# A change to a kernel

A Trainium2 kernel in Tile for eight cores. Each change is traced through the code before it is run; then its result is given, and at the end why.

## The inputs

From the reference program:

~~~python
D_MODEL = 2048
BATCH = 1
SEQ = 256
DEPTH = 1
D_MIX = D_MODEL
DA_WIDTH = D_MIX // 2
DA_HEADS = 8
DA_V_DIM = DA_WIDTH // DA_HEADS
DA_HEAD_DIM = DA_V_DIM // 2
HG_WIDTH = D_MIX - DA_WIDTH
HG_HEADS = 8
HG_V_DIM = HG_WIDTH // HG_HEADS
HG_K_DIM = 128
HG_KEY_WIDTH = HG_HEADS * HG_K_DIM
HG_CHUNK = 64
SPLIT_SIZES = (DA_WIDTH, DA_WIDTH, DA_WIDTH, HG_KEY_WIDTH, HG_KEY_WIDTH, HG_WIDTH, HG_WIDTH)
D_IN = sum(SPLIT_SIZES)
Q_BLOCK = 128
NUM_BUCKETS = 32
MAX_DISTANCE = 128
N_MEM = 256
MEM_HEADS = 4
MEM_HEAD_DIM = D_MODEL // MEM_HEADS
D_FF = 5632
CONV_WIDTH = 3
EPS = 1e-6
kernel_name = "hymba_diffattn_hgrn2_convffn_block"
_drawn_inputs = setup_float32
def setup_float32(seed: int = 0) -> dict:
    key = jax.random.key(0)
    ks = jax.random.split(key, 24)
    f32 = jnp.float32
    def nrm(k, shape, scale):
        return jax.random.normal(k, shape, f32) * scale
    def gain(k, shape):
        return 1.0 + 0.1 * jax.random.normal(k, shape, f32)
    L = DEPTH
    return {
        "x": nrm(ks[0], (BATCH, SEQ, D_MODEL), 1.0),
        "mem": nrm(ks[1], (BATCH, N_MEM, D_MODEL), 1.0),
        "w_in": nrm(ks[2], (L, D_MODEL, D_IN), D_MODEL ** -0.5),
        "w_out": nrm(ks[3], (L, D_MIX, D_MODEL), D_MIX ** -0.5),
        "norm_mix_w": gain(ks[4], (L, D_MODEL)),
        "lam_q1": nrm(ks[5], (L, DA_HEAD_DIM), 0.1),
        "lam_k1": nrm(ks[6], (L, DA_HEAD_DIM), 0.1),
        "lam_q2": nrm(ks[7], (L, DA_HEAD_DIM), 0.1),
        "lam_k2": nrm(ks[8], (L, DA_HEAD_DIM), 0.1),
        "da_subln_w": gain(ks[9], (L, DA_V_DIM)),
        "hg_lb_raw": nrm(ks[10], (L + 1, HG_KEY_WIDTH), 0.5),
        "hg_norm_w": gain(ks[11], (L, HG_V_DIM)),
        "rel_bias": nrm(ks[12], (NUM_BUCKETS, DA_HEADS), 0.5),
        "norm_mem_w": gain(ks[13], (L, D_MODEL)),
        "mem_kv_norm_w": gain(ks[14], (L, D_MODEL)),
        "w_mq": nrm(ks[15], (L, D_MODEL, D_MODEL), D_MODEL ** -0.5),
        "w_mkv": nrm(ks[16], (L, D_MODEL, 2 * D_MODEL), D_MODEL ** -0.5),
        "w_mo": nrm(ks[17], (L, D_MODEL, D_MODEL), D_MODEL ** -0.5),
        "norm_ffn_w": gain(ks[18], (L, D_MODEL)),
        "w_up": nrm(ks[19], (L, D_MODEL, 2 * D_FF), D_MODEL ** -0.5),
        "conv_w": nrm(ks[20], (L, CONV_WIDTH, 2 * D_FF), CONV_WIDTH ** -0.5),
        "conv_b": nrm(ks[21], (L, 2 * D_FF), 0.02),
        "w_down": nrm(ks[22], (L, D_FF, D_MODEL), D_FF ** -0.5),
        "final_norm_w": gain(ks[23], (D_MODEL,)),
    }
def setup_float32(seed=0):
    import zlib
    import numpy as np
    out = dict(_drawn_inputs(seed))
    spreads = {}
    factors = {'lam_q1': 33.6,
     'lam_k2': 2.791,
     'norm_mem_w': 5.917,
     'mem_kv_norm_w': 4.142,
     'conv_b': 13.361}
    for name, (base, spread) in spreads.items():
        noise = np.random.default_rng([zlib.crc32(name.encode()), seed]).standard_normal(out[name].shape)
        drawn = base * np.exp(spread * noise) if base else spread * noise
        out[name] = __import__('jax').numpy.asarray(drawn.astype(out[name].dtype))
    for name, factor in factors.items():
        out[name] = (out[name] * factor).astype(out[name].dtype)
    return out
def setup_inputs():
    return {k: jnp.asarray(v).astype(jnp.bfloat16) for k, v in setup_float32(0).items()}
~~~

## The kernel

This version passes the check below. Parts that the changes do not touch are left out, as marked.

~~~python
import math
import numpy as np
import concourse.bass as bass
from concourse import mybir
BF = mybir.dt.bfloat16
FH = mybir.dt.float16
F32 = mybir.dt.float32
I16 = mybir.dt.int8
ALU = mybir.AluOpType
ACTF = mybir.ActivationFunctionType
AX = mybir.AxisListType
GROUPS = [list(range(8))]
ALL8 = ("core_a", "core_b", "hbm")
D = 2048
EPS = 1e-6
NEG = -1e30
def input_shard_spec():
    return {
        "x": (None, None, ALL8),
        "w_in": (None, None, ALL8),
        "w_out": (None, None, ALL8),
        "w_mo": (None, None, ALL8),
        "w_down": (None, None, ALL8),
        "w_mq": (None, ALL8, None),
        "mem": (None, ALL8, None),
        "rel_bias": (None, ALL8),
        "hg_lb_raw": (None, ALL8),
    }
def t5_bucket_ranges():
    n = np.arange(0, 256)
    nf = np.maximum(n, 1).astype(np.float32)
    large = 16 + (np.log(nf / np.float32(16)) / np.float32(math.log(128 / 16)) * np.float32(16)).astype(np.int32)
    large = np.minimum(large, 31)
    b = np.where(n < 16, n, large)
    out = []
    for k in range(32):
        idx = np.nonzero(b == k)[0]
        if len(idx):
            out.append((k, int(idx[0]), int(idx[-1])))
    return out
def kernel(tc, ins, outs):
    nc = tc.nc
    V, S, P, T, SY = nc.vector, nc.scalar, nc.gpsimd, nc.tensor, nc.sync
    pid = SY.partition_id()
    pidT, pidV, pidS = T.partition_id(), V.partition_id(), S.partition_id()
    baseV = V.compute_val((8 - pidV) * 256)
    offV = [V.compute_val((baseV + i * 256) & 1792) for i in range(8)]
    offT = [T.compute_val((i + (pidT + (i + 1)) // 8) * 256) for i in range(7)]
    sb = tc.alloc_tile_pool(name="sb", bufs=1)
    wk = tc.alloc_tile_pool(name="wk", bufs=2)
    pp = tc.alloc_tile_pool(name="pp", bufs=6, space=bass.MemoryType.PSUM)
    pm = tc.alloc_tile_pool(name="pm", bufs=2, space=bass.MemoryType.PSUM)
    dr = tc.alloc_tile_pool(name="dr", bufs=1, space=bass.MemoryType.DRAM)
    def bank(name, dt=F32):
        return pp.tile([128, 512 if dt == F32 else 1024], dt, name=name, tag="b")
    def mbank(name, dt=F32):
        return pm.tile([128, 512 if dt == F32 else 1024], dt, name=name, tag="m")
    SYNC = mybir.DependencyInfo(mybir.DependencyClass.Sync, mybir.DependencyReason.DATA)
    class Ordered:
        def __enter__(self):
            self.g = tc.manual_schedule(engines={mybir.EngineType.DVE, mybir.EngineType.Activation})
            self.g.__enter__()
        def __exit__(self, *a):
            self.g.__exit__(*a)
    order_pe = tc.manual_schedule(engines={mybir.EngineType.PE, mybir.EngineType.SP})
    order_pe.__enter__()
    def ag(dst, src, stream, pat="R p f -> S p R f", rearrange=False):
        with tc.collective(replica_groups=GROUPS, shared_outs=[dst], sems=1, stream=stream) as cc:
            (recv,) = cc.sems
            kw = {"rearrange": pat} if rearrange else {"repeat": pat}
            inc = cc.remote_dma_broadcast_einops(dst, src, remote_sem=recv, **kw)
            cc.wait_inc(recv, inc, acquire=[dst])
    start = Ordered()
    start.__enter__()
    prA = sb.tile([16, 128], BF, name="prA")
    S.dma_start(out=prA[:], in_=ins["norm_mix_w"][0].rearrange("(k p) -> k p", p=128))
    S.preload_act_table_set("natural_log_exp_and_others")
    chain = []
    gates = {}
    def bulk(out, in_, lag=3, gate=None):
        d = SY.dma_start(out=out, in_=in_)
        if gate is not None:
            gates.setdefault(gate, []).append(d)
        if len(chain) >= lag:
            tc.add_manual_dep(d.ins, chain[-lag].ins.name, SYNC, reason="bounded number of bulk loads in flight")
        chain.append(d)
        return d
    ones_b = sb.tile([128, 128], BF, name="ones_b")
    V.memset(ones_b[:], 1.0)
    pw0 = bank("pw0")
    def raise_clock(*ns):
        for n in ns:
            T.matmul(
                pw0[:, 0 : n * 128].rearrange("p (a b) -> p a b", a=n),
                ones_b[:],
                ones_b[:].unsqueeze(1).broadcast_to([128, n, 128]),
                start=True,
                stop=True,
            )
    raise_clock(4, 4)
    T.matmul(pw0[:, 0:64], ones_b[:], ones_b[:, bass.ds(pidT * 8, 64)], start=True, stop=True)
    raise_clock(2)
    tabr = sb.tile([1, 32], BF, name="tabr")
    S.dma_start(out=tabr[:], in_=ins["rel_bias"].rearrange("b o -> o b"))
    prB = sb.tile([64, 128], BF, name="prB")
    V.memset(prB[:], 0.0)
    prC = sb.tile([32, 128], BF, name="prC")
    V.memset(prC[:], 0.0)
    lam_in = sb.tile([128, 4, 64], BF, name="lam_in")
    xr = sb.tile([128, 2, 256], BF, name="xr")
    fnw = sb.tile([128, 256], BF, name="fnw")
    toep = sb.tile([128, 256], BF, name="toep")
    vecd = dr.tile([1, 384], BF, name="vecd")
    rowB, cwr = {}, {}
    vec = sb.tile([1, 384], BF, name="vec", tag="Rv")
    V.memset(vec[:], NEG)
    V.memset(vec[0:1, bass.ds(pidV * 8, 8)], NEG)
    x_v = ins["x"][0].rearrange("(t p) n -> p t n", p=128)
    ks = [2 * r + kk for kk in range(2) for r in range(8)]
    w_in = sb.tile([128, 16, 896], BF, name="w_in", tag="R28")
    wi_v = ins["w_in"][0].rearrange("(k p) n -> p k n", p=128)
    jm = sb.tile([128, 2 * D], BF, name="jm", tag="R8d")
    mjk, min_ = jm[0:32, 0:D], jm[0:32, D : 2 * D]
    wkvq = sb.tile([128, 12288], BF, name="wkvq", tag="R24")
# ... lines 125 to 128 left out
    w_out = sb.tile([128, 16, 256], BF, name="w_out", tag="R8o")
    wo_v = ins["w_out"][0].rearrange("(k p) n -> p k n", p=128)
    w_mo = sb.tile([128, 16, 256], BF, name="w_mo", tag="R8m")
    wmo_v = ins["w_mo"][0].rearrange("(k p) n -> p k n", p=128)
    w_up = sb.tile([128, 16, 2, 704], BF, name="w_up")
    wu_v = ins["w_up"][0].rearrange("(k p) (s n) -> p k s n", p=128, s=2)
    SY.dma_start(out=xr[:], in_=x_v)
    small = [(prC[0:16], ins["mem_kv_norm_w"][0].rearrange("(k p) -> k p", p=128))]
    small.append((prC[16:17, :], ins["da_subln_w"][0:1]))
    small.append((prC[17:18, :], ins["hg_norm_w"][0:1]))
    small.append((prC[18:20, :], ins["hg_lb_raw"][0:2]))
    for i, nm in enumerate(("norm_mem_w", "norm_ffn_w")):
        small.append(
            (prC[20 + 2 * i : 22 + 2 * i, :], ins[nm][0:1, bass.ds(pid * 256, 256)].rearrange("o (t p) -> (o t) p", p=128))
        )
    for i, nm in enumerate(("lam_q1", "lam_q2", "lam_k1", "lam_k2")):
        small.append((lam_in[:, i, :], ins[nm][0:1].broadcast_to([128, 64])))
    cw_v = ins["conv_w"][0].rearrange("j (s n) -> j s n", s=2)
    cb_v = ins["conv_b"].rearrange("o (s n) -> o s n", s=2)
    for j in range(4):
        src = cw_v[j] if j < 3 else cb_v[0]
        rr = j * 10
        small.append(
            (
                prB[rr : rr + 10, :],
                src[:, bass.ds(pid * 704 + 64, 640)].rearrange("s (t p) -> s t p", p=128),
            )
        )
        for s in range(2):
            cwr[(j, s)] = 128 + rr + s * 5
        rr = 40 + j
        small.append((prB[rr : rr + 1, :].rearrange("o (s n) -> o s n", s=2), src[:, bass.ds(pid * 704, 64)].unsqueeze(0)))
        cwr[(j, "m")] = 128 + rr
    for k in range(16):
        d = SY.dma_start(out=w_in[:, k], in_=wi_v[:, ks[k]])
        if k == 2:
            gates["x"] = [d]
        if k == 3:
            SY.dma_start(out=min_, in_=ins["mem"][0])
        for o_, i_ in small[k : k + 1] if k < 10 else ():
            SY.dma_start(out=o_, in_=i_)
    idb = sb.tile([128, 128], BF, name="idb")
    V.memset(idb[:], 0.0)
    P.affine_select(
        out=idb[:], in_=idb[:], pattern=[[-1, 128]], compare_op=ALU.not_equal, fill=1.0, base=0, channel_multiplier=1
    )
    xT = sb.tile([128, 16, 256], BF, name="xT", tag="R8c")
    xTs = sb.tile([128, 2, 256], BF, name="xTs", tag="R8b")
    xsp = sb.tile([128, 2], F32, name="xsp")
    xsr = sb.tile([128, 8, 2], F32, name="xsr")
    xpt = [mbank("xpt", BF), mbank("xpt", BF)]
    for kk in range(2):
        for t in range(2):
            T.transpose(xpt[kk][:, t * 128 : t * 128 + 128], xr[:, t, kk * 128 : kk * 128 + 128], idb[:])
    pvpA = bank("pvpA", BF)
    T.transpose(pvpA[:, 0:16], prA[:], idb[0:16, 0:16])
    raise_clock(4, 4, 4, 4, 4)
    pvA = sb.tile([128, 16], F32, name="pvA")
    w_inh = w_in[:].bitcast(FH)
    def w_scale(k):
        V.tensor_scalar_mul(w_inh[:, k], w_in[:, k], pvA[:, ks[k] : ks[k] + 1])
    x_done = V.tensor_copy(xTs[:, 0], xpt[0][:, 0:256])
    ag(xT[:, 0:8], xTs[:, 0], "x0")
    for d in gates["x"]:
        tc.add_manual_dep(d.ins, x_done.ins.name, SYNC, reason="after the exchange of x")
    V.tensor_copy(pvA[:], pvpA[:, 0:16])
    w_scale(0)
    x_done = V.tensor_copy(xTs[:, 1], xpt[1][:, 0:256])
    ag(xT[:, 8:16], xTs[:, 1], "x1")
    for t in range(2):
        S.activation(jm[:, 0:256], xr[:, t], ACTF.Square, accum_out=xsp[:, t : t + 1])
    ag(xsr[:], xsp[:], "xs")
    for b, lo, hi in t5_bucket_ranges():
        n = hi - lo + 1
        d = P.tensor_copy(vec[0:1, 255 - hi : 255 - lo + 1], tabr[0:1, b : b + 1].broadcast_to([1, n]))
        tc.add_manual_dep(d.ins, x_done.ins.name, SYNC, reason="after the exchange of x")
    P.dma_start(out=vecd[:], in_=vec[:])
    exb = sb.tile([128, 128], BF, name="exb")
    d = P.memset(exb[:], 0.0)
    tc.add_manual_dep(d.ins, x_done.ins.name, SYNC, reason="after the exchange of x")
    P.affine_select(
        out=exb[:], in_=exb[:], pattern=[[1, 128]], compare_op=ALU.not_equal, fill=1.0, base=-127, channel_multiplier=1
    )
    for h in range(2):
        for t in range(2):
            bulk(wq[:, t, h * 1024 : h * 1024 + 1024], wq_v[:, t, h * 1024 : h * 1024 + 1024])
    for kq in range(4):
        bulk(
            wkv[:, 0, kq * 4 : kq * 4 + 4],
            wkv_v[:, 0, kq * 4 : kq * 4 + 4, bass.ds(pid * 256, 256)],
            gate="proj" if kq > 1 else None,
        )
    bulk(toep[:], bass.AP(vecd.tensor, vecd.offset, [[1, 128], [1, 256]]))
    for kq in range(4):
        bulk(wkv[:, 1, kq * 4 : kq * 4 + 4], wkv_v[:, 1, kq * 4 : kq * 4 + 4, bass.ds(pid * 256, 256)])
    late = small[10:]
    for kq in range(4):
        bulk(w_out[:, kq * 4 : kq * 4 + 4], wo_v[:, kq * 4 : kq * 4 + 4])
        SY.dma_start(out=late[kq][0], in_=late[kq][1])
    up_loads = [(448, 704, s, k0, 4) for s in range(2) for k0 in range(0, 16, 4)]
    up_loads += [(0, 448, s, k0, 2) for s in range(2) for k0 in range(0, 16, 2)]
    def load_up():
        up_gates = {1: "lg0", 3: "lg", 6: "p0", 8: "x2s", 10: "x2"}
        for i, (lo, hi, s, k0, nk_) in enumerate(up_loads):
            bulk(
                w_up[:, k0 : k0 + nk_, s, lo:hi],
                wu_v[:, k0 : k0 + nk_, s, bass.ds(pid * 704 + lo, hi - lo)],
                lag=3 if i < 8 else 6,
                gate=up_gates.get(i),
            )
    for kq in range(4):
        bulk(w_mo[:, kq * 4 : kq * 4 + 4], wmo_v[:, kq * 4 : kq * 4 + 4], gate={2: "mix0", 3: "mix"}.get(kq))
        SY.dma_start(out=late[4 + kq][0], in_=late[4 + kq][1])
    load_up()
    SY.dma_start(
        out=fnw[:],
        in_=ins["final_norm_w"].rearrange("(o n) -> o n", o=1)[:, bass.ds(pid * 256, 256)].broadcast_to([128, 256]),
    )
    idh = sb.tile([128, 128], FH, name="idh")
    V.tensor_copy(idh[:], idb[:])
    epsc = sb.tile([128, 1], F32, name="epsc")
    V.memset(epsc[:], EPS)
    mhalf = sb.tile([128, 1], F32, name="mhalf")
    V.memset(mhalf[:], -0.5)
    levels = [64, 32, 16, 8, 4, 2, 1]
    mats = sb.tile([128, 9, 128], BF, name="mats")
    d = S.copy(mats[:], ones_b[:].unsqueeze(1).broadcast_to([128, 9, 128]))
    tc.add_manual_dep(d.ins, x_done.ins.name, SYNC, reason="after the exchange of x")
    masks = {}
    for b in levels[3:]:
        masks[b] = sb.tile([128, 128], I16, name=f"mask{b}")
    def aff(ap, pattern, op, base, cm):
        P.affine_select(out=ap, in_=ap, pattern=pattern, compare_op=op, fill=0.0, base=base, channel_multiplier=cm)
    aff(mats[:, 0], [[-1, 128]], ALU.is_gt, 0, 1)
    aff(mats[:, 8], [[1, 128]], ALU.is_ge, 0, -1)
    for li, b in enumerate(levels):
        n = 64 // b
        mv = mats[:, li + 1].rearrange("p (n t b) -> p n t b", t=2, b=b)
        lo, hi = mv[:, :, 0], mv[:, :, 1]
        aff(lo, [[-2 * b, n], [-1, b]], ALU.is_gt, 0, 1)
# ... lines 269 to 271 left out
    mdiag = sb.tile([128, 128], I16, name="mdiag")
    V.tensor_copy(mdiag[:], idh[:])
    pvB = sb.tile([128, 64], F32, name="pvB")
    pvC = sb.tile([128, 32], F32, name="pvC")
    def load_pvB():
        pvpB = mbank("pvpB", BF)
        T.transpose(pvpB[:, 0:64], prB[:], idb[0:64, 0:64])
        V.tensor_copy(pvB[:], pvpB[:, 0:64])
    def load_pvC():
        pvpC = mbank("pvpC", BF)
        T.transpose(pvpC[:, 0:32], prC[:], idb[0:32, 0:32])
        V.tensor_copy(pvC[:], pvpC[:, 0:32])
    def col(i):
        return pvC[:, i : i + 1] if i < 128 else pvB[:, i - 128 : i - 127]
    def rstd_from(ss, n, name, act=False):
        r = wk.tile(list(ss.shape), F32, name=name, tag=name)
        V.tensor_scalar(r[:], ss, 1.0 / n, EPS, op0=ALU.mult, op1=ALU.add)
        if act:
            S.activation(r[:], r[:], ACTF.Ln)
            S.activation(r[:], r[:], ACTF.Exp, scale=-0.5)
        else:
            P.tensor_tensor(r[:], r[:], mhalf[:, 0:1].broadcast_to(list(ss.shape)), op=ALU.pow)
        return r
    def warm(n):
        pw = mbank("pw")
        for _ in range(n):
            T.matmul(pw[:], idb[:], mats[:, 0:4].rearrange("p a b -> p (a b)"), start=True, stop=True)
    snd = sb.tile([128, 2048], FH, name="snd", tag="R8a")
    pj = [bank(f"pj{i}") for i in range(4)]
    def proj(k):
        for i in range(7):
            T.matmul(
                pj[i // 2][:, (i % 2) * 256 : (i % 2) * 256 + 256],
                w_inh[:, k, i * 128 : i * 128 + 128],
                xT[:, k],
                start=(k == 0 and i % 2 == 0),
                stop=(k == 15),
                skip_group_check=True,
            )
    for k in range(3):
        if k:
            w_scale(k)
        proj(k)
    w_scale(3)
    for k in range(4, 10):
        w_scale(k)
    for k in range(3, 6):
        proj(k)
    load_pvC()
    nmr = sb.tile([128, 2], F32, name="nmr")
    V.tensor_scalar_mul(nmr[:], pvC[:, 20:22], 512.0**-0.5)
    mr = sb.tile([32, 1], F32, name="mr")
    S.activation(mjk, min_, ACTF.Square, accum_out=mr[:])
    S.activation(mr[:], mr[:], ACTF.Ln, scale=1.0 / D, bias=epsc[0:32])
    S.activation(mr[:], mr[:], ACTF.Exp, scale=-0.5)
    xss = sb.tile([128, 2], F32, name="xss")
    V.tensor_reduce(xss[:], xsr[:].rearrange("p r t -> p t r"), AX.X, ALU.add)
    S.activation(xss[:], xss[:], ACTF.Ln, scale=1.0 / D, bias=epsc[:])
    S.activation(xss[:], xss[:], ACTF.Exp, scale=-0.5)
    lb = sb.tile([128, 4], F32, name="lb")
    V.tensor_sub(lb[:, 0:1], col(19), col(18))
    S.activation(lb[:, 1:2], lb[:, 0:1], ACTF.Exp)
    w_scale(10)
    m16 = min_.bitcast(FH)
    V.tensor_scalar_mul(m16, min_, mr[:])
    lamt = sb.tile([128, 2, 64], F32, name="lamt")
    V.tensor_mul(lamt[:], lam_in[:, 0:2], lam_in[:, 2:4])
    lams = sb.tile([128, 4], F32, name="lams")
    V.tensor_reduce(lams[:, 0:2], lamt[:], AX.X, ALU.add)
    S.activation(lams[:, 0:2], lams[:, 0:2], ACTF.Exp)
    w_scale(11)
    for k in range(6, 10):
        proj(k)
# ... lines 345 to 347 left out
    mS = sb.tile([128, 16, 32], FH, name="mS", tag="Rv")
# ... lines 349 to 353 left out
    mT = sb.tile([128, 8, 16, 32], FH, name="mT", tag="R8b")
    ag(mT[:].rearrange("p r k n -> p r (k n)"), mS[:].rearrange("p k n -> p (k n)"), "mem")
    for b in levels[3:]:
        d = P.memset(masks[b][:], 0)
        tc.add_manual_dep(d.ins, mem_done.ins.name, SYNC, reason="after the exchange of the memory")
# ... lines 359 to 364 left out
    for k in range(12, 16):
        w_scale(k)
    def diag(r, name):
        dg = sb.tile([128, 2, 256], BF, name=name, tag="R1a")
        rh = sb.tile([128, 2], BF, name=name + "h")
        V.tensor_copy(rh[:], r[:])
        rl = sb.tile([128, 2], F32, name=name + "l")
        V.tensor_sub(rl[:], r[:], rh[:])
        for t in range(2):
            o = t * 128
            V.tensor_scalar_mul(dg[:, 0, o : o + 128], idh[:], r[:, t : t + 1])
            S.mul(dg[:, 1, o : o + 128], idh[:], rl[:, t : t + 1])
        return dg
    def rows(dst, dg):
        for i in range(2):
            T.matmul(dst, ones_b[:], dg[:, i], start=(i == 0), stop=(i == 1))
    xdg = diag(xss, "xdg")
    R1 = sb.tile([128, 256], F32, name="R1", tag="R1b")
    KO = 12
    for k in range(10, KO):
        proj(k)
    for ii in ((0, 1), (2, 3), (4, 5), (6,)):
        for i in ii:
            for k in range(KO, 16):
                T.matmul(
                    pj[i // 2][:, (i % 2) * 256 : (i % 2) * 256 + 256],
                    w_inh[:, k, i * 128 : i * 128 + 128],
                    xT[:, k],
                    start=False,
                    stop=(k == 15),
                    skip_group_check=True,
                )
            if i == 1:
                pR1 = mbank("pR1")
                rows(pR1[:, 0:256], xdg)
                V.tensor_copy(R1[:], pR1[:, 0:256])
                V.memset(snd[:, bass.ds(offV[7], 256)], 0.0)
        for i in ii:
            snd_done = V.tensor_mul(
                snd[:, bass.ds(offV[i], 256)], pj[i // 2][:, (i % 2) * 256 : (i % 2) * 256 + 256], R1[:]
            )
    wqT = sb.tile([128, 16, 256], BF, name="wqT", tag="R8c")
    for g in range(4):
        pt = (bank if g > 1 else mbank)("wqp", BF)
        for k in range(4):
            for t in range(2):
# ... lines 411 to 414 left out
                )
        (V.tensor_copy if g > 1 else S.copy)(wqT[:, g * 4 : g * 4 + 4].rearrange("p a b -> p (a b)"), pt[:])
    V.tensor_scalar_add(lb[:, 1:2], lb[:, 1:2], 1.0)
    V.reciprocal(lb[:, 2:3], lb[:, 1:2])
    V.tensor_scalar(lb[:, 3:4], lb[:, 2:3], -1.0, 1.0, op0=ALU.mult, op1=ALU.add)
    V.tensor_scalar_mul(lb[:, 0:1], lb[:, 3:4], -1.0)
    lbv, oml, noml = lb[:, 2:3], lb[:, 3:4], lb[:, 0:1]
    sub8 = sb.tile([128, 1], F32, name="sub8")
# ... lines 423 to 425 left out
    nlam = lams[:, 3:4]
    start.__exit__(None, None, None)
    rc = sb.tile([128, 2048], FH, name="rc", tag="R4")
    ag(
        rc[:].rearrange("p (r f) -> p r f", r=8),
        snd[:].rearrange("p (r f) -> p r f", r=8),
# ... lines 432 to 435 left out
    for d in gates["proj"]:
        tc.add_manual_dep(d.ins, snd_done.ins.name, SYNC, reason="after the exchange of the projection")
    heads = Ordered()
    heads.__enter__()
    kvs = sb.tile([128, 4, 256], FH, name="kvs", tag="R2")
    kvx = sb.tile([128, 5, 2048], FH, name="kvx", tag="R28")
# ... lines 442 to 444 left out
    Asb = sb.tile([128, 2, 1024], FH, name="Asb")
    def kv_send(s):
        ag(kva[:, s], kvs[:, 2 * s : 2 * s + 2].rearrange("p a b -> p (a b)"), f"kv{s}")
    def kv_proj(s):
        pk = mbank("pk")
        for k in range(16):
            for ct in range(2):
# ... lines 452 to 459 left out
                if ct == 1 and k == 15:
                    def out():
                        if s == 0:
                            S.copy(kvs[:, 0:2].rearrange("p a b -> p (a b)"), pk[:])
                            kv_send(0)
                        else:
                            held["v"] = vt = sb.tile([128, 512], FH, name="vt", tag="R1a")
                            V.tensor_copy(vt[:], pk[:])
                    pend.append(out)
                yield 1
    def mem_work():
        yield from kv_proj(0)
        yield from kv_proj(1)
        for dt in range(2):
            for hp in range(2):
                pa = (bank if dt else mbank)("pa")
                for hh in range(2):
                    h = hp * 2 + hh
                    for i in range(4):
# ... lines 479 to 486 left out
                        if hh == 1 and i == 3:
                            if hp:
                                pend.append(
                                    lambda dt=dt, pa=pa: S.mul(Asb[:, dt, 512:1024], pa[:], nmr[:, dt : dt + 1])
                                )
                            else:
                                pend.append(
                                    lambda dt=dt, pa=pa: V.tensor_scalar_mul(Asb[:, dt, 0:512], pa[:], nmr[:, dt : dt + 1])
# ... lines 495 to 497 left out
    def flush():
        while pend:
            pend.pop(0)()
    def fill(n):
        flush()
        for _ in range(n):
            if len(pend) > 1 or next(mw, 0) == 0:
                return
    pq, ph, pvi, pg = bank("pq"), bank("ph"), bank("pvi"), bank("pg")
    fill(12)
# ... lines 508 to 514 left out
    qz = sb.tile([128, 2, 256], FH, name="qz")
    d = P.memset(qz[:], 0.0)
    tc.add_manual_dep(d.ins, mem_done.ins.name, SYNC, reason="after the exchange of the memory")
    kT = sb.tile([128, 256], FH, name="kT")
    q16 = sb.tile([128, 256], FH, name="q16")
    vi = sb.tile([128, 2, 2, 128], FH, name="vi")
    def inv1pexp_a(src, name):
        e = wk.tile([128, 256], F32, name=name + "e", tag="f1k", bufs=5)
        S.activation(e[:], src, ACTF.Exp, scale=-1.0)
        return e
    def inv1pexp_b(e):
        V.tensor_scalar(e[:], e[:], 1.0, 1e18, op0=ALU.add, op1=ALU.min)
        S.activation(e[:], e[:], ACTF.Ln)
        S.activation(e[:], e[:], ACTF.Exp, scale=-1.0)
    fr = inv1pexp_a(ph[:, 256:512], "f")
    S.mul(qz[0:64, 0], pq[0:64, 0:256], 0.125)
    V.tensor_scalar(fr[:], fr[:], 1.0, 1e18, op0=ALU.add, op1=ALU.min)
    S.mul(qz[64:128, 1], pq[64:128, 0:256], 0.125)
    V.tensor_copy(kT[:], pq[:, 256:512])
# ... lines 534 to 536 left out
    lf = sb.tile([128, 256], FH, name="lf")
    S.activation(lf[:], fr[:], ACTF.Ln, scale=oml, bias=lbv)
    k16 = sb.tile([128, 256], FH, name="k16")
    P.tensor_scalar(k16[:], fr[:], noml, oml, op0=ALU.mult, op1=ALU.add)
    nk = [128, 256]
    lg = []
# ... lines 543 to 552 left out
    lft = sb.tile([128, 256], FH, name="lft")
    Ah = sb.tile([128, 3, 128], FH, name="Ah")
    d = P.memset(Ah[:], 0.0)
    tc.add_manual_dep(d.ins, mem_done.ins.name, SYNC, reason="after the exchange of the memory")
    def gram(dst, lhs, rhs):
        for blk in range(2):
            T.matmul(
                dst[:, blk * 128 : blk * 128 + 128],
                lhs[:, blk * 128 : blk * 128 + 128],
                rhs[:, blk * 128 : blk * 128 + 128],
                start=True,
                stop=True,
            )
    mx = sb.tile([128, 4], F32, name="mx")
    sm = sb.tile([128, 4], F32, name="sm")
    ex = sb.tile([128, 2, 2, 256], FH, name="ex")
    aa = sb.tile([128, 2, 256], FH, name="aa")
    aTs = sb.tile([128, 3, 128], FH, name="aTs")
    def soft_max(qb):
        n = nk[qb]
        V.tensor_reduce(
            mx[:, qb * 2 : qb * 2 + 2],
            lg[qb][:, 0 : 2 * n].rearrange("p (m n) -> p m n", m=2),
            AX.X,
            ALU.max,
            negate=True,
        )
    def soft_exp(qb):
        n = nk[qb]
        for m in range(2):
            i = qb * 2 + m
            S.activation(
                ex[:, qb, m, 0:n], lg[qb][:, m * n : m * n + n], ACTF.Exp, bias=mx[:, i : i + 1], accum_out=sm[:, i : i + 1]
            )
    def soft_b(qb):
        n = nk[qb]
        rs = wk.tile([128, 2], F32, name="rs", tag="rs")
        V.reciprocal(rs[:], sm[:, qb * 2 : qb * 2 + 2])
        r1 = wk.tile([128, 1], F32, name="r1", tag="r1")
        V.tensor_mul(r1[:], rs[:, 1:2], nlam)
        tmp = wk.tile([128, 256], F32, name="atmp", tag="f1k", bufs=5)
        V.tensor_scalar_mul(tmp[:, 0:n], ex[:, qb, 1, 0:n], r1[:])
        V.scalar_tensor_tensor(aa[:, qb, 0:n], ex[:, qb, 0, 0:n], rs[:, 0:1], tmp[:, 0:n], ALU.mult, ALU.add)
    lv = [128] + levels
    ees = []
    def decay(g):
        pdd = bank("pdd")
        pv4 = pdd[:].rearrange("p (l b t) -> p l b t", l=2, b=2)
        for blk in range(2):
            lw = lft[:, blk * 128 : blk * 128 + 128]
            if g == 0 and blk == 1:
                T.matmul(pv4[:, 0, 1], lw, mats[:, 8], start=True, stop=True)
                T.matmul(pv4[:, 1, 1], lw, mats[:, 1], start=True, stop=True)
            else:
                T.matmul(pv4[:, :, blk], lw, mats[:, 2 * g : 2 * g + 2], start=True, stop=True)
        ee = wk.tile([128, 2, 256], FH, name="ee", tag="h1k", bufs=5)
        S.activation(ee[:].rearrange("p a b -> p (a b)"), pdd[:], ACTF.Exp)
        ees.append(ee)
    kqa = sb.tile([128, 2, 256], FH, name="kqa", tag="R1a")
    kqb = sb.tile([128, 2, 256], FH, name="kqb", tag="R1b")
    kqc = sb.tile([128, 2, 2, 256], FH, name="kqc", tag="R2s")
    kqs, pls = {0: kqa, 1: kqb, 2: kqc[:, 0], 3: kqc[:, 1]}, {}
    def level_mul(g, eng):
        kqg = kqs[g]
        for l2 in range(2):
            b = lv[2 * g + l2]
            eev = ees[g][:, l2].rearrange("p (n t b) -> p n t b", t=2, b=b)
            kqv = kqg[:, l2].rearrange("p (n t b) -> p n t b", t=2, b=b)
            kv_ = k16[:].rearrange("p (n t b) -> p n t b", t=2, b=b)
            qv_ = q16[:].rearrange("p (n t b) -> p n t b", t=2, b=b)
            eng.tensor_mul(kqv[:, :, 0], kv_[:, :, 0], eev[:, :, 0])
            eng.tensor_mul(kqv[:, :, 1], qv_[:, :, 1], eev[:, :, 1])
    def level_gram(g):
        pl = bank("pl")
        for l2 in range(2):
            kq = kqs[g][:, l2]
            if lv[2 * g + l2] == 128:
                T.matmul(pl[:, 0:128], kq[:, 0:128], kq[:, 128:256], start=True, stop=True)
            else:
                gram(pl[:, l2 * 256 : l2 * 256 + 256], kq, kq)
        pls[g] = pl
    def level_out(g):
        for l2 in range(2):
            b = lv[2 * g + l2]
            plv = pls[g][:, l2 * 256 : l2 * 256 + 256].rearrange("p (a b) -> p a b", a=2)
            if b == 128:
                S.copy(Ah[:, 2], plv[:, 0])
            elif b >= 16:
                for o in range(0, 128, 2 * b):
                    S.copy(Ah[o : o + b, 0:2, o + b : o + 2 * b], plv[o : o + b, :, o + b : o + 2 * b])
            else:
                V.copy_predicated(Ah[:, 0:2], masks[b][:].unsqueeze(1).broadcast_to([128, 2, 128]), plv)
    mixs = sb.tile([128, 512], FH, name="mixs", tag="Rv")
    mixall = sb.tile([128, 2, 8, 256], FH, name="mixall", tag="R8a")
    rro = {}
    def head_sq(i, po):
        sqo = wk.tile([128, 256], BF, name="sqo", tag="sqo")
        S.activation(sqo[:], po[:, 0:256], ACTF.Square)
        return sqo
    def head_sum(i, sqo):
        pso = bank("pso")
        T.matmul(pso[:, 0:256], ones_b[:], sqo[:], start=True, stop=True)
        rr_ = wk.tile([128, 256], F32, name="rro", tag="f1k", bufs=5)
        S.activation(rr_[:], pso[:, 0:256], ACTF.Ln, scale=1.0 / 128, bias=epsc[:])
        S.activation(rr_[:], rr_[:], ACTF.Exp, scale=-0.5)
        rro[i] = rr_
    def head_send(i, src, w):
        o = i * 256
        last = V.scalar_tensor_tensor(mixs[:, o : o + 256], src, w, rro[i][:], ALU.mult, ALU.mult)
        ag(mixall[:, i], mixs[:, o : o + 256], f"mix{i}")
        return last
    soft_max(0)
    ge = inv1pexp_a(pg[:, 0:256], "g")
    V.tensor_copy(lft[:], tb[:, 0:256])
    soft_exp(0)
    soft_max(1)
    V.tensor_scalar(ge[:], ge[:], 1.0, 1e18, op0=ALU.add, op1=ALU.min)
    V.tensor_copy(vi[:].rearrange("p t a b -> p (t a b)"), pvi[:])
    fill(6)
# ... lines 672 to 721 left out
    sg = sb.tile([128, 256], F32, name="sg")
# ... lines 723 to 725 left out
    for d in gates["mix0"]:
        tc.add_manual_dep(d.ins, mix_done.ins.name, SYNC, reason="after the first exchange of the heads")
    og = wk.tile([128, 256], F32, name="og", tag="f1k", bufs=5)
# ... lines 729 to 735 left out
    for d in gates["mix"]:
        tc.add_manual_dep(d.ins, mix_done.ins.name, SYNC, reason="after the exchange of the heads")
# ... lines 738 to 740 left out
    flush()
    heads.__exit__(None, None, None)
    mid = Ordered()
    mid.__enter__()
    x12 = sb.tile([128, 2, 512], F32, name="x12", tag="R4")
    x1f, x2f = x12[:, 0], x12[:, 1]
    x1h = sb.tile([128, 512], FH, name="x1h")
    x1w = sb.tile([128, 512], FH, name="x1w")
    sq1 = sb.tile([128, 512], BF, name="sq1", tag="sq")
# ... lines 750 to 771 left out
    def x1_evac(t):
        o = t * 256
        done = V.tensor_copy(x1h[:, o : o + 256], pxs[t][:, 0:256])
        S.activation(sq1[:, o : o + 256], pxs[t][:, 0:256], ACTF.Square)
        S.copy(x1f[:, o : o + 256], pxs[t][:, 0:256])
        return done
    def x1_weigh(t):
        for dt in range(2):
            o = t * 256 + dt * 128
            S.mul(x1w[:, o : o + 128], x1f[:, o : o + 128], col(22 + dt))
    lgs = sb.tile([128, 2, 8, 128], FH, name="lgs", tag="R8d")
    st1 = sb.tile([64, 2, 8], F32, name="st1")
    st1r = sb.tile([64, 2, 8], F32, name="st1r")
# ... lines 785 to 801 left out
    def sum1(t):
        ps = mbank("ps1")
        for q in range(2):
            for dt in range(2):
                o = t * 256 + dt * 128 + q * 64
                T.matmul(ps[0:64, q : q + 1], sq1[:, o : o + 64], ones_b[:, 0:1], start=(dt == 0), stop=(dt == 1))
        V.tensor_copy(
            st1[:, t].rearrange("p (h q) -> p h q", q=2), ps[0:64, 0:2].unsqueeze(1).broadcast_to([64, 4, 2])
        )
        ag(st1r[:, t].unsqueeze(2), st1[:, t].unsqueeze(2), f"st1{t}", "R p S f -> S p R f", True)
    lgrv = kvx[:, 4].rearrange("p (t r f) -> p t r f", t=2, r=8)
    def logits_send(t):
        for hp in range(2):
            done = (S.copy if hp == 0 else V.tensor_copy)(
                lgs[:, t, hp * 4 : hp * 4 + 4].rearrange("p a b -> p (a b)"), pLs[(t, hp)][:]
            )
        ag(lgrv[:, t], lgs[:, t], f"lg{t}", "R p S f -> S p R f", True)
        return done
    Bsb = sb.tile([128, 4, 512], FH, name="Bsb")
    pbs = {}
    def b_head(h, kts=(0, 1)):
        pb = pbs[h] if h in pbs else (bank if h % 2 else mbank)("pb")
        for kt in kts:
            for i in range(4):
# ... lines 826 to 835 left out
    def b_out(h):
        pb = pbs[h]
        (V.tensor_copy if h == 1 else S.copy)(Bsb[:, h], pb[:])
    for t in range(2):
        x1_mm(t, 0, (0, 1))
# ... lines 841 to 848 left out
    for d in gates["lg0"]:
        tc.add_manual_dep(d.ins, x1h_done.ins.name, SYNC, reason="after the first exchange of the logits")
# ... lines 851 to 856 left out
    for d in gates["lg"]:
        tc.add_manual_dep(d.ins, lgs_done.ins.name, SYNC, reason="after the exchange of the logits")
    pTa = sb.tile([128, 2, 8, 128], FH, name="pTa", tag="R8c")
    pTs = sb.tile([128, 2, 128], FH, name="pTs")
    sx = {}
    def soft_sum(t):
        pl2 = sx[t] = bank("pl2")
        for kt in range(2):
            for r in range(8):
                T.matmul(
                    pl2[0:64, kt * 128 : kt * 128 + 128],
                    lgrv[:, t, r, kt * 64 : kt * 64 + 64],
                    idh[:],
                    start=(r == 0),
                    stop=(r == 7),
                )
    rs1s = {}
    def rs1_of(t):
        ss1 = sb.tile([64, 1], F32, name=f"ss1{t}")
        V.tensor_reduce(ss1[:], st1r[:, t], AX.X, ALU.add)
        S.activation(ss1[:], ss1[:], ACTF.Ln, scale=1.0 / D, bias=epsc[0:64])
        S.activation(ss1[:], ss1[:], ACTF.Exp, scale=-0.5)
        rs1s[t] = ss1
    def soft_row(t):
        pl2, rs1 = sx[t], rs1s[t]
        mx1 = sb.tile([64, 2], F32, name=f"mx1{t}")
        V.tensor_reduce(mx1[:, 0:1], pl2[0:64, 0:256], AX.X, ALU.max, negate=True)
        V.tensor_mul(mx1[:, 1:2], mx1[:, 0:1], rs1[:])
        pe = wk.tile([64, 256], FH, name="pe", tag="h1k", bufs=5)
        sm1 = sb.tile([64, 1], F32, name=f"sm1{t}")
        last = S.activation(pe[:], pl2[0:64, 0:256], ACTF.Exp, bias=mx1[:, 1:2], scale=rs1[:], accum_out=sm1[:])
        return pe, sm1, last
    def soft_norm(t, pe, sm1):
        rm1 = sb.tile([64, 1], F32, name=f"rm1{t}")
        V.reciprocal(rm1[:], sm1[:])
        pn = wk.tile([64, 256], FH, name="pn", tag="h1k", bufs=5)
        V.tensor_scalar_mul(pn[:], pe[:], rm1[:])
        return pn
    def soft_send(t, pn):
        pTp = bank("pTp", FH)
        for kt in range(2):
            T.transpose(pTp[:, kt * 64 : kt * 64 + 64], pn[:, kt * 128 : kt * 128 + 128], idh[0:64, 0:64])
        done = V.tensor_copy(pTs[:, t], pTp[:, 0:128])
        ag(pTa[:, t], pTs[:, t], f"p{t}")
        return done
    x2w = sb.tile([128, 512], FH, name="x2w")
    x2a = sb.tile([128, 2, 2, 8, 128], FH, name="x2a", tag="R8b")
    px2s = {}
    def x2_send(t):
# ... lines 906 to 916 left out
        for dt in range(2):
            o = dt * 128
            done = V.scalar_tensor_tensor(
# ... lines 920 to 923 left out
                ALU.mult,
                ALU.add,
            )
            ag(x2a[:, t, dt], x2w[:, t * 256 + o : t * 256 + o + 128], f"x2{t}{dt}")
        return done
    def x2_full(t):
        o = t * 256
        for dt in range(2):
            V.tensor_add(
                x2f[:, o + dt * 128 : o + dt * 128 + 128], px2s[t][dt][:, 0:128], x1f[:, o + dt * 128 : o + dt * 128 + 128]
            )
        S.activation(sq2[:, o : o + 256], x2f[:, o : o + 256], ACTF.Square)
    def sum2():
        for t in range(2):
            o = t * 256
            for dt in range(2):
                T.matmul(
                    ps2[:, t : t + 1], sq2[:, o + dt * 128 : o + dt * 128 + 128], ones_b[:, 0:1], start=(dt == 0), stop=(dt == 1)
                )
        return V.tensor_copy(st2[:], ps2[:, 0:2])
    wmx = sb.tile([128, 16, 2, 64], BF, name="wmx", tag="R8a")
    conv = {}
    def wmx_copy(s_):
        d = V.tensor_copy(wmx[:, :, s_], w_up[:, :, s_, 0:64])
        tc.add_manual_dep(
            d.ins,
            conv["vec"].ins.name,
            mybir.DependencyInfo(mybir.DependencyClass.NoSync, mybir.DependencyReason.DATA),
            reason="the tile before the mixed one",
        )
    rs1_of(0)
# ... lines 955 to 964 left out
    for d in gates["p0"]:
        tc.add_manual_dep(d.ins, sent.ins.name, SYNC, reason="after the exchange of the probabilities")
# ... lines 967 to 975 left out
    tc.add_manual_dep(
        silu_set.ins,
        last_exp.ins.name,
        mybir.DependencyInfo(mybir.DependencyClass.NoSync, mybir.DependencyReason.DATA),
        reason="the last exponential",
    )
    sq2 = sb.tile([128, 512], BF, name="sq2", tag="sq")
    st2 = sb.tile([128, 2], F32, name="st2")
# ... lines 984 to 987 left out
    for d in gates["x2s"]:
        tc.add_manual_dep(d.ins, sent.ins.name, SYNC, reason="after the exchange of x2")
    x2_full(1)
    mid.__exit__(None, None, None)
    wd = sb.tile([128, 44, 256], BF, name="wd", tag="R24")
    wd_v = ins["w_down"][0].rearrange("(r f) n -> r f n", r=8)
    for par in range(2):
        bulk(
            wd[par * 64 : par * 64 + 64, 40:44],
            wd_v[par::2, 0:64].rearrange("r p n -> p r n"),
        )
    wd5 = wd[:, 0:40].rearrange("p (t r) n -> p t r n", r=8)
    for t in (4, 3, 2, 1, 0):
        for h in range(2):
            bulk(wd5[:, t, h * 4 : h * 4 + 4], wd_v[h * 4 : h * 4 + 4, 64 + t * 128 : 192 + t * 128].rearrange("r p n -> p r n"))
    x2h = sb.tile([128, 512], FH, name="x2h")
    P.tensor_copy(x2h[:], x2f)
    pus = {}
    def up_mm(key, lhs, ts):
        if key not in pus:
            pus[key] = bank("pu")
        for dt in range(2):
            for r in range(8):
                if len(ts) == 2:
                    dst, src = pus[key][:, 0:256], x2a[:, :, dt, r]
                else:
                    t = ts[0]
                    dst, src = pus[key][:, t * 128 : t * 128 + 128], x2a[:, t, dt, r]
                T.matmul(dst, lhs(2 * r + dt), src, start=(dt + r == 0), stop=(dt + r == 8), skip_group_check=True)
    def up_out(key, idx):
        pu = pus[key]
        ub = wk.tile([128, 258], FH, name="ub", tag="ub", bufs=3)
        P.memset(ub[:, 0:2], 0.0)
        V.tensor_mul(ub[:, 2:258], pu[:, 0:256], R2[:])
        c1 = wk.tile([128, 256], F32, name="c1", tag="f1k", bufs=5)
        conv["last"] = S.activation(c1[:], ub[:, 2:258], ACTF.Identity, bias=col(idx[3]), scale=col(idx[2]))
        c2 = wk.tile([128, 256], F32, name="c2", tag="f1k", bufs=5)
        conv["vec"] = V.scalar_tensor_tensor(c2[:], ub[:, 1:257], col(idx[1]), c1[:], ALU.mult, ALU.add)
        return ub, c2
    order = [4, 3, 2, 1, 0]
    def lhs_of(key):
        if key == "m":
            return lambda kt: wmx[:, kt].rearrange("p s n -> p (s n)")
        s_, t_ = key
        return lambda kt: w_up[:, kt, s_, 64 + t_ * 128 : 192 + t_ * 128]
    def up_tile(key, idx):
        if key not in pus:
            up_mm(key, lhs_of(key), (0, 1))
        return up_out(key, idx)
    gall = sb.tile([128, 5, 8, 256], FH, name="gall", tag="R28")
    gm = sb.tile([64, 8, 256], FH, name="gm", tag="R8d")
    gmp = sb.tile([128, 4, 256], FH, name="gmp")
# ... lines 1040 to 1042 left out
    up_mm(first[1], lhs_of(first[1]), (0,))
    x2_done = sum2()
    st2r = sb.tile([128, 8, 2], F32, name="st2r")
    ag(st2r[:], st2[:], "st2")
    for d in gates["x2"]:
        tc.add_manual_dep(d.ins, x2_done.ins.name, SYNC, reason="after the exchange of x2")
    ss2 = sb.tile([128, 2], F32, name="ss2")
    V.tensor_reduce(ss2[:], st2r[:].rearrange("p r t -> p t r"), AX.X, ALU.add)
    rs2 = rstd_from(ss2[:], D, "rs2")
    for key in first[2:]:
# ... lines 1053 to 1058 left out
    R2 = sb.tile([128, 256], F32, name="R2", tag="R1b")
# ... lines 1060 to 1063 left out
    def side_a(i):
        t = order[i]
        ia = [cwr[(j, 0)] + t for j in range(4)]
        ub, c2 = up_tile((0, t), ia)
        ca = wk.tile([128, 256], F32, name="ca", tag="f1k", bufs=5)
        V.scalar_tensor_tensor(ca[:], ub[:, 0:256], col(ia[0]), c2[:], ALU.mult, ALU.add)
        sas[i] = sa = wk.tile([128, 256], FH, name="sa", tag="h1k", bufs=5)
        S.activation(sa[:], ca[:], ACTF.Silu)
    def side_b(i):
        t = order[i]
        ib = [cwr[(j, 1)] + t for j in range(4)]
        ub, c2 = up_tile((1, t), ib)
        cb = wk.tile([128, 256], FH, name="cb", tag="cb")
        V.scalar_tensor_tensor(cb[:], ub[:, 0:256], col(ib[0]), c2[:], ALU.mult, ALU.add)
        gts = wk.tile([128, 256], FH, name="gts", tag="gts", bufs=4)
        V.tensor_mul(gts[:], sas[i][:], cb[:])
        ag(gall[:, t], gts[:], f"g{i}")
    def mixed():
        ub, c2 = up_tile("m", idx)
        ca = wk.tile([128, 256], F32, name="cam", tag="f1k", bufs=5)
        V.scalar_tensor_tensor(ca[0:64], ub[0:64, 0:256], col(idx[0])[0:64], c2[0:64], ALU.mult, ALU.add)
        cb = wk.tile([64, 256], FH, name="cbm", tag="cb")
        V.scalar_tensor_tensor(cb[:], ub[64:128, 0:256], col(idx[0])[64:128], c2[64:128], ALU.mult, ALU.add)
        sa = wk.tile([128, 256], FH, name="sa", tag="h1k", bufs=5)
        S.activation(sa[0:64], ca[0:64], ACTF.Silu)
        gts = sb.tile([64, 256], FH, name="gtm")
        V.tensor_mul(gts[:], sa[0:64], cb[:])
        ag(gm[:], gts[:], "gm")
    for i in range(2):
        side_a(i)
# ... lines 1094 to 1105 left out
    def parts(t):
        if t == 0:
            return [(pd0[:, 0:256], 0, 256)]
        return [(pd1[c][:, 0:128], c * 128, c * 128 + 128) for c in range(2)]
    def down_x2(t, dst, c0, c1):
        for dt in range(c0 // 128, (c1 + 127) // 128):
            a0, a1 = max(c0, dt * 128), min(c1, dt * 128 + 128)
            T.matmul(
                dst[:, a0 - c0 : a1 - c0],
                x2h[:, t * 256 + dt * 128 : t * 256 + dt * 128 + 128],
                idh[:, a0 - dt * 128 : a1 - dt * 128],
                start=(a0 == c0),
                stop=False,
                skip_group_check=True,
            )
    def down_mixed(t, dst, c0, c1):
        for q in range(4):
            T.matmul(
                dst,
                gmp[:, q, t * 128 : t * 128 + 128],
                wd[:, 40 + q, c0:c1],
                start=False,
                stop=False,
                skip_group_check=True,
            )
    def down(t, i, dst, c0, c1):
        ft = order[i]
        for r in range(8):
            T.matmul(
                dst,
                gall[:, ft, r, t * 128 : t * 128 + 128],
                wd[:, ft * 8 + r, c0:c1],
                start=False,
                stop=(i == 4 and r == 7),
                skip_group_check=True,
            )
# ... lines 1142 to 1156 left out
    x3w = sb.tile([128, 2, 256], FH, name="x3w")
    xf = sb.tile([128, 2, D], FH, name="xf", tag="R8o")
    xf0 = xf[:, 0].rearrange("p (r n) -> p r n", r=8)
    xf1 = xf[:, 1].rearrange("p (r n) -> p r n", r=8)
    st3 = sb.tile([128, 3], F32, name="st3")
    st3r0 = sb.tile([128, 8, 1], F32, name="st3r0")
    st3r1 = sb.tile([128, 8, 2], F32, name="st3r1")
    ot = sb.tile([128, 2, D], BF, name="ot", tag="R8m")
    o_v = outs[0][0].rearrange("(t p) n -> p t n", p=128)
    def square3(t, c0, c1, i):
        jk = wk.tile([128, 256], F32, name="j3", tag="f1k", bufs=5)
        S.activation(jk[:, 0 : c1 - c0], (pd1[i - 1] if t else pd0)[:, 0 : c1 - c0], ACTF.Square, accum_out=st3[:, i : i + 1])
    def weigh3(t, c0, c1):
        return V.tensor_mul(x3w[:, t, c0:c1], (pd1[min(c0, 1)] if t else pd0)[:, 0 : c1 - c0], fnw[:, c0:c1])
    def fin_rs(t, src):
        ss3 = sb.tile([128, 1], F32, name=f"ss3{t}")
        V.tensor_reduce(ss3[:], src.rearrange("p r c -> p (r c)"), AX.X, ALU.add)
        S.activation(ss3[:], ss3[:], ACTF.Ln, scale=1.0 / D, bias=epsc[:])
        S.activation(ss3[:], ss3[:], ACTF.Exp, scale=-0.5)
        return ss3
    def fin_out(t, rs3):
        ov, xv = ot[:, t].rearrange("p (r n) -> p r n", r=8), (xf1 if t else xf0)
        S.mul(ov[:, 6:8], xv[:, 6:8], rs3[:])
        for r in (0, 2, 4):
            V.tensor_scalar_mul(ov[:, r : r + 2], xv[:, r : r + 2], rs3[:])
        return [
            q.dma_start(out=o_v[:, t, r * 256 : r * 256 + 512], in_=ot[:, t, r * 256 : r * 256 + 512])
            for r, q in ((0, SY), (2, SY), (4, SY), (6, S if t else SY))
        ]
    with Ordered():
        ln_set = S.preload_act_table_set("natural_log_exp_and_others")
        tc.add_manual_dep(
# ... lines 1189 to 1211 left out
~~~

## The check

Each version is built for the chip and then run in the instruction-level simulator with its race detector on. The run must end, and the outputs must be finite and agree with the reference within bounds. A version can fail by a data race, a semaphore race, a deadlock, NaN or inf, wrong values, a read of memory that it has not written, or a refusal by the build. The simulator fills memory that was never written with NaN and refuses most reads of bytes that still belong to an earlier tile. Tile gives a tile its slot at its first write; tiles of one tag take their slots in the order in which the code first writes them, while other ready work may be reordered; a deadlock over slots is found when the kernel is built.

## Change 1, to the kernel above

~~~diff
--- before.py
+++ after.py
@@ -99,7 +99,7 @@
             )
     raise_clock(4, 4)
     T.matmul(pw0[:, 0:64], ones_b[:], ones_b[:, bass.ds(pidT * 8, 64)], start=True, stop=True)
-    raise_clock(2)
+    raise_clock(2, 4, 1)
     tabr = sb.tile([1, 32], BF, name="tabr")
     S.dma_start(out=tabr[:], in_=ins["rel_bias"].rearrange("b o -> o b"))
     prB = sb.tile([64, 128], BF, name="prB")
@@ -160,22 +160,25 @@
         small.append((prB[rr : rr + 1, :].rearrange("o (s n) -> o s n", s=2), src[:, bass.ds(pid * 704, 64)].unsqueeze(0)))
         cwr[(j, "m")] = 128 + rr
     for k in range(16):
-        d = SY.dma_start(out=w_in[:, k], in_=wi_v[:, ks[k]])
-        if k == 2:
-            gates["x"] = [d]
-        if k == 3:
+        bulk(w_in[:, k], wi_v[:, ks[k]], gate="x" if k == 3 else None)
+        if k == 7:
             SY.dma_start(out=min_, in_=ins["mem"][0])
-        for o_, i_ in small[k : k + 1] if k < 10 else ():
+        for o_, i_ in small[k - 4 : k - 3] if 4 <= k < 14 else ():
             SY.dma_start(out=o_, in_=i_)
     idb = sb.tile([128, 128], BF, name="idb")
     V.memset(idb[:], 0.0)
     P.affine_select(
         out=idb[:], in_=idb[:], pattern=[[-1, 128]], compare_op=ALU.not_equal, fill=1.0, base=0, channel_multiplier=1
     )
-    xT = sb.tile([128, 16, 256], BF, name="xT", tag="R8c")
-    xTs = sb.tile([128, 2, 256], BF, name="xTs", tag="R8b")
+    xTt = sb.tile([128, 4128], BF, name="xTt", tag="R8c")
+    xT0 = xTt[:, 0:2048].rearrange("p (r n) -> p r n", r=8)
+    xT1 = xTt[:, 2048:4128].rearrange("p (r n) -> p r n", r=8)
+    xsr = xT1[:, :, 256:260].rearrange("p r (h t) -> p t h r", h=2)
+    xTs0 = sb.tile([128, 256], BF, name="xTs0")
+    xTs1 = sb.tile([128, 260], BF, name="xTs1", tag="R1b")
     xsp = sb.tile([128, 2], F32, name="xsp")
-    xsr = sb.tile([128, 8, 2], F32, name="xsr")
+    def xT(k):
+        return xT1[:, k - 8, 0:256] if k >= 8 else xT0[:, k]
     xpt = [mbank("xpt", BF), mbank("xpt", BF)]
     for kk in range(2):
         for t in range(2):
@@ -187,17 +190,20 @@
     w_inh = w_in[:].bitcast(FH)
     def w_scale(k):
         V.tensor_scalar_mul(w_inh[:, k], w_in[:, k], pvA[:, ks[k] : ks[k] + 1])
-    x_done = V.tensor_copy(xTs[:, 0], xpt[0][:, 0:256])
-    ag(xT[:, 0:8], xTs[:, 0], "x0")
+    x_done = V.tensor_copy(xTs0[:], xpt[0][:, 0:256])
+    ag(xT0, xTs0[:], "x0")
     for d in gates["x"]:
         tc.add_manual_dep(d.ins, x_done.ins.name, SYNC, reason="after the exchange of x")
     V.tensor_copy(pvA[:], pvpA[:, 0:16])
     w_scale(0)
-    x_done = V.tensor_copy(xTs[:, 1], xpt[1][:, 0:256])
-    ag(xT[:, 8:16], xTs[:, 1], "x1")
     for t in range(2):
         S.activation(jm[:, 0:256], xr[:, t], ACTF.Square, accum_out=xsp[:, t : t + 1])
-    ag(xsr[:], xsp[:], "xs")
+    for k in range(1, 4):
+        w_scale(k)
+    V.tensor_copy(xTs1[:, 256:258], xsp[:])
+    V.tensor_sub(xTs1[:, 258:260], xsp[:], xTs1[:, 256:258])
+    x2_done = V.tensor_copy(xTs1[:, 0:256], xpt[1][:, 0:256])
+    ag(xT1, xTs1[:], "x1")
     for b, lo, hi in t5_bucket_ranges():
         n = hi - lo + 1
         d = P.tensor_copy(vec[0:1, 255 - hi : 255 - lo + 1], tabr[0:1, b : b + 1].broadcast_to([1, n]))
@@ -205,7 +211,7 @@
     P.dma_start(out=vecd[:], in_=vec[:])
     exb = sb.tile([128, 128], BF, name="exb")
     d = P.memset(exb[:], 0.0)
-    tc.add_manual_dep(d.ins, x_done.ins.name, SYNC, reason="after the exchange of x")
+    tc.add_manual_dep(d.ins, x2_done.ins.name, SYNC, reason="after the exchange of x")
     P.affine_select(
         out=exb[:], in_=exb[:], pattern=[[1, 128]], compare_op=ALU.not_equal, fill=1.0, base=-127, channel_multiplier=1
     )
@@ -253,7 +259,7 @@
     levels = [64, 32, 16, 8, 4, 2, 1]
     mats = sb.tile([128, 9, 128], BF, name="mats")
     d = S.copy(mats[:], ones_b[:].unsqueeze(1).broadcast_to([128, 9, 128]))
-    tc.add_manual_dep(d.ins, x_done.ins.name, SYNC, reason="after the exchange of x")
+    tc.add_manual_dep(d.ins, x2_done.ins.name, SYNC, reason="after the exchange of x")
     masks = {}
     for b in levels[3:]:
         masks[b] = sb.tile([128, 128], I16, name=f"mask{b}")
@@ -303,16 +309,13 @@
             T.matmul(
                 pj[i // 2][:, (i % 2) * 256 : (i % 2) * 256 + 256],
                 w_inh[:, k, i * 128 : i * 128 + 128],
-                xT[:, k],
+                xT(k),
                 start=(k == 0 and i % 2 == 0),
                 stop=(k == 15),
                 skip_group_check=True,
             )
     for k in range(3):
-        if k:
-            w_scale(k)
         proj(k)
-    w_scale(3)
     for k in range(4, 10):
         w_scale(k)
     for k in range(3, 6):
@@ -325,7 +328,7 @@
     S.activation(mr[:], mr[:], ACTF.Ln, scale=1.0 / D, bias=epsc[0:32])
     S.activation(mr[:], mr[:], ACTF.Exp, scale=-0.5)
     xss = sb.tile([128, 2], F32, name="xss")
-    V.tensor_reduce(xss[:], xsr[:].rearrange("p r t -> p t r"), AX.X, ALU.add)
+    V.tensor_reduce(xss[:], xsr, AX.XY, ALU.add)
     S.activation(xss[:], xss[:], ACTF.Ln, scale=1.0 / D, bias=epsc[:])
     S.activation(xss[:], xss[:], ACTF.Exp, scale=-0.5)
     lb = sb.tile([128, 4], F32, name="lb")
@@ -389,7 +392,7 @@
                 T.matmul(
                     pj[i // 2][:, (i % 2) * 256 : (i % 2) * 256 + 256],
                     w_inh[:, k, i * 128 : i * 128 + 128],
-                    xT[:, k],
+                    xT(k),
                     start=False,
                     stop=(k == 15),
                     skip_group_check=True,
~~~

### Trace

1. Hunks, in order.
- `raise_clock(2, 4, 1)`: two more matmuls into PSUM tile `pw0` (tag "b"), n=4 and n=1.
- The w_in loop: 16 loads now go through `bulk` (lag 3). Gate "x" moves from k=2 to k=3, the `mem` load from k=3 to k=7, and the small loads from k=0..9 to k=4..13.
- Tiles: `xT` becomes `xTt` [128,4128] BF on R8c with views `xT0`, `xT1`, `xsr`. `xTs` (R8b) becomes `xTs0` (own tag) and `xTs1` [128,260] (tag R1b). The separate `xsr` tile goes, and `xT` becomes a function.
- Exchange: "x0" from `xTs0`; "x1" carries 256 columns plus 4 of statistics; "xs" is removed; `w_scale(1..3)` are pulled forward.
- `exb` and `mats` wait for `x2_done`; the `vec` copies keep `x_done`, now the first copy.
- `proj` and the late loop use `xT(k)`; the early `w_scale` calls are removed.
- `xss` is reduced over `AX.XY`.

2. Does `raise_clock(2, 4, 1)` stay legal? n=4 writes columns 0:512 and n=1 writes 0:128, as [128,1,128] from `ones_b`. Each fits the 2 KiB bank and has start=True, and all are on the PE queue. The Trainium skill states that matmuls complete in program order. Nothing printed reads `pw0`. Closed.

3. w_in loads by hand. `bulk` appends to `chain`, which is empty at first.
- k=0,1,2: no dependency.
- k=3: depends on load 0, and `gates["x"]=[d3]` later adds `x_done`.
- k=4 depends on load 1, k=6 on load 3, k=15 on load 12.
- The first wq load depends on load 13.

All edges point backwards on the ordered SP queue, except d3 to `x_done`, a Vector copy. `x_done` needs `xpt[0]`, from transposes of `xr` (loaded ahead of the loop) and `idb` (memset plus affine_select). PE before those transposes needs only `ones_b`. Vector before `x_done` holds memsets. None needs load 3 or later, so there is no cycle.

4. Does anything between d3 and its release hang? Vector order after `x_done`: `pvA` (from `prA`, a ScalarE load, and `pvpA`), `w_scale(0)`, then `w_scale(1)`, `(2)`, `(3)`, then the three writes of `xTs1`. `w_scale(3)` reads `w_in[:, 3]`, loaded by d3, which waits on `x_done` only, earlier on that queue. "x1" goes out after it. If SP issues parts of the exchange, they sit behind the w_in loads, none of which waits for an exchange to arrive. No deadlock here.

5. Small loads. `small` has 1+3+2+4 = 10 entries before the conv loop, plus 2 per j for j=0..3: 18. But are the first ten those ten? Yes, indices 0..9. With `small[k - 4 : k - 3] if 4 <= k < 14`, k=4 gives index 0, k=9 index 5, k=13 index 9. `late = small[10:]` has eight and the two loops of four take them all. `load_pvC()` reads `prC`, filled by indices 0..5; `lam_in` by 6..9. `min_` is loaded at k=7 and read by `S.activation(mjk, min_, ...)` later. The junk write `jm[:, 0:256]` is disjoint from columns D:2D. Every byte read still has its writer.

6. Shapes of the gathered tile. 4128-2048 = 2080 = 8*260, so `xT1` is [128,8,260]. `xT0` is [128,8,256]. The destinations are disjoint: bytes 0:4096 and 4096:8256. Pattern "R p f -> S p R f" with f=256 for "x0" and f=260 for "x1" matches source widths 256 and 260. `ks` is kk=0 for positions 0..7 and kk=1 for 8..15. `xT(0)` is `xT0[:, 0]`, `xT(7)` is `xT0[:, 7]`, `xT(8)` is `xT1[:, 0, 0:256]`, `xT(15)` is `xT1[:, 7, 0:256]`. `xTs0` comes from `xpt[0]` (kk=0), `xTs1` from `xpt[1]`. The operands stay bf16, even-byte aligned and unit-step.

7. Is all of `xTs1` written before the send? `tensor_copy` writes 256:258 and `tensor_sub` 258:260. The last copy writes 0:256, and `ag(xT1, xTs1[:], "x1")` follows, so it depends on all three. `tensor_sub` reads columns 256:258 written just before by the same engine; Tile tracks that RAW. Its inputs are fp32 and bf16, both in SBUF from partition 0, so neither the quadrant rule nor a dtype rule is hit. `xsp` is written for t=0,1 by the two activations issued ahead in code.

8. Do the statistics survive? hi = bf16(s), and lo = s-hi in bf16 leaves a relative error of about 2^-17. The sum goes through x^-0.5, so the result is unharmed. `xsr` is `"p r (h t) -> p t h r"`, h=2: column 256 + 2h + t, giving hi of t at 256+t and lo of t at 258+t. Shape [128,2,2,8] with steps 1, 2, 260. `AX.XY` reduces h and r, 16 terms, to [128,2], matching `xss[:]`. The output is fp32, so no low-precision accumulation arises. The values land in the same meaning as the old eight-term sum. The reduce is ordered after the "x1" arrival by `acquire=[dst]`.

9. Slots. R8c: `xTt`, `wqT`, `pTa` in code order; `wqT` waits for all readers of `xTt`, the last being the late loop. R1b: `xTs1` (520 B), `R1`, `kqb`, `R2`. `R1` is first written by `V.tensor_copy(R1[:], pR1...)` after the late matmuls of i=1, which need "x1" anyway, and it waits for the send to finish reading `xTs1`. Nothing in that send needs `R1`. R8b now starts with `mT`, with one less predecessor. PSUM: `xpt[1]` is freed by `x2_done`; the next mbank (`pvpC`) takes the slot of `xpt[0]`. No stale read found.

10. Moved waits. The `vec` copies now wait on the first copy, which orders traffic only; their data is `tabr` and `vec`'s memsets. `vecd` still precedes `toep`. The name `x2_done` is rebound by `x2_done = sum2()` before `gates["x2"]` uses it. In `proj`, `w_scale(1)` and `(2)` are now ahead in code and remain tracked writers of `w_inh`.

11. Space. Growth is +64 (R8c) +512 (`xTs0`) -64 (`xsr`) = 512 bytes. The printed big tiles: w_up 45056, R28 28672, R24 24576, five R8 tags 40960, R8c 8256, R4 4096 make 151616. The rest of the printed tiles bring it to roughly 212600 of about 212800. Further tiles sit in omitted lines, so the total cannot be formed. This remains the one open risk, with no printed line showing overflow.

12. Omitted lines (345 to 364 partly) could mention `xT` or `xsr`; they are not shown and are not guessed at.

13. Weighing: the riskiest new access is the `AX.XY` read of `xsr` inside `xT1`. It is closed by the writes to 256:258 and 258:260 before `ag(xT1, xTs1[:], "x1")`. The load chain has no cycle and the indices match. The forecast is that the version passes, with tight SBUF space the main doubt.

Verdict before the run: it passes the check (chance of passing: 80 in 100).

### Result

The version passed the check.

## Why change 1 passed

A near version produced NaN or inf:

~~~text
concourse.bass_interp.WorkerFailure: Worker process crashed during simulation: 4 (exit code 1), 6 (exit code 1)
Worker 4 raised bass_rust.NonfiniteError: xTs1_277 has 2 nan elements, 0.006009615384615385%
(The other workers' errors are in this exception's `raised`, and on stderr.)
~~~

From that version to this one:

~~~diff
--- before.py
+++ after.py
@@ -174,8 +174,8 @@
     xT0 = xTt[:, 0:2048].rearrange("p (r n) -> p r n", r=8)
     xT1 = xTt[:, 2048:4128].rearrange("p (r n) -> p r n", r=8)
-    xsr = xTt[:].bitcast(F32)[:, 1024:2064].rearrange("p (r n) -> p r n", r=8)[:, :, 128:130]
+    xsr = xT1[:, :, 256:260].rearrange("p r (h t) -> p t h r", h=2)
     xTs0 = sb.tile([128, 256], BF, name="xTs0")
     xTs1 = sb.tile([128, 260], BF, name="xTs1", tag="R1b")
-    xsp = xTs1[:].bitcast(F32)[:, 128:130]
+    xsp = sb.tile([128, 2], F32, name="xsp")
     def xT(k):
         return xT1[:, k - 8, 0:256] if k >= 8 else xT0[:, k]
@@ -201,4 +201,6 @@
     for k in range(1, 4):
         w_scale(k)
+    V.tensor_copy(xTs1[:, 256:258], xsp[:])
+    V.tensor_sub(xTs1[:, 258:260], xsp[:], xTs1[:, 256:258])
     x2_done = V.tensor_copy(xTs1[:, 0:256], xpt[1][:, 0:256])
     ag(xT1, xTs1[:], "x1")
@@ -327,5 +329,5 @@
     S.activation(mr[:], mr[:], ACTF.Exp, scale=-0.5)
     xss = sb.tile([128, 2], F32, name="xss")
-    V.tensor_reduce(xss[:], xsr.rearrange("p r t -> p t r"), AX.X, ALU.add)
+    V.tensor_reduce(xss[:], xsr, AX.XY, ALU.add)
     S.activation(xss[:], xss[:], ACTF.Ln, scale=1.0 / D, bias=epsc[:])
     S.activation(xss[:], xss[:], ACTF.Exp, scale=-0.5)
~~~

The place most likely to break is the pair of fp32 sums of squares travelling inside a bf16 tile. The near version made `xsp` a view, `xTs1[:].bitcast(F32)[:, 128:130]`, so the two fp32 words filled bf16 columns 256:260. Read as bf16, the high half of each word is a sensible number. The low half is arbitrary mantissa bits, and those read as NaN when the exponent field happens to be all ones and the fraction is not zero.

The message fits: 2 NaN of 128 × 260 = 33280 elements is 0.0060096 %. A column never written would hold 128 NaNs, not 2. Only workers 4 and 6 are named, as a data-dependent pattern would have it. The message names the tile but no instruction, so the reader that tripped is likely the send of `xTs1`. That the finiteness test read `xTs1` as bf16 here comes from the message, not from the Trainium skill.

This version keeps `xsp` in its own F32 tile. `V.tensor_copy(xTs1[:, 256:258], xsp[:])` stores the rounded sum and `V.tensor_sub(xTs1[:, 258:260], xsp[:], xTs1[:, 256:258])` the remainder, all real bf16 numbers. `V.tensor_reduce(xss[:], xsr, AX.XY, ALU.add)` adds both parts over eight cores, 16 terms, into fp32. A plain byte copy would have carried the near version's words intact, so its failure is likely the checker's alone (not run on a chip).

The trace in hindsight. The forecast was right. Steps 7 and 8 decided it: all 260 columns of `xTs1` are written before the send, and the high and low parts sum back under `"p r (h t) -> p t h r"`. One detail is wrong: step 4 says that d3 waits on `x_done` only, but `bulk` also makes it wait for load 0, as step 3 says; that load waits for nothing later, so the conclusion stands. The trace asked about precision and layout but not why the sum is split instead of bitcast, so the risk that the near run shows is closed only implicitly. Step 4's "If SP issues parts of the exchange" is a guess, and step 12 leaves hidden lines open. The pass settles, for the build, step 11's doubt about SBUF space; it also settles the hidden lines and the cycle question of steps 3 and 4.

To carry over. When fp32 values are packed into a bf16 tile for one exchange, check that each bf16 element is a finite number in its own right, as a rounded part and a remainder are; raw fp32 halves can read as NaN in the simulator's check.
